# A change to a kernel

A Trainium2 kernel in raw Bass. Each change is traced through the code before it is run; then its result is given, and at the end why.

## The inputs

From the reference program:

~~~python
D_MODEL = 1024
BATCH = 1
SEQ = 256
DEPTH = 2
GRID_W = 64
N_MEM = 256
HEAD_DIM = 64
N_MIX_HEADS = D_MODEL // HEAD_DIM
ML_HEADS = (3 * N_MIX_HEADS) // 8
NA_HEADS = (N_MIX_HEADS - ML_HEADS) // 2
GLA_HEADS = N_MIX_HEADS - ML_HEADS - NA_HEADS
ML_DIM = ML_HEADS * HEAD_DIM
NA_DIM = NA_HEADS * HEAD_DIM
GLA_DK = HEAD_DIM // 2
GLA_KDIM = GLA_HEADS * GLA_DK
GLA_VDIM = GLA_HEADS * HEAD_DIM
D_MIX = ML_DIM + NA_DIM + GLA_VDIM
GLA_RANK = 16
GLA_TAU = 16.0
NA_KH_MAX = 8
NA_KW = 16
ML_CHUNK = 128
GLA_CHUNK = 64
X_HEADS = 4
X_HEAD_DIM = D_MODEL // X_HEADS
D_FF = ((8 * D_MODEL // 3 + 127) // 128) * 128
EPS = 1e-6
IN_SIZES = (ML_DIM, ML_DIM, ML_DIM, ML_DIM, 4 * ML_HEADS,
            NA_DIM, NA_DIM, NA_DIM,
            GLA_KDIM, GLA_KDIM, GLA_VDIM, GLA_VDIM, 2 * GLA_RANK)
IN_COLS = sum(IN_SIZES)
kernel_name = 'hybrid_mlstm_natten_gla_encoder'
~~~

The reference program's inputs, by name, type and shape:

~~~text
x: float32 [1, 256, 1024]
mem: float32 [1, 256, 1024]
mix_norm_g: float32 [2, 1024]
w_in: float32 [2, 1024, 3512]
ml_conv_w: float32 [2, 3, 768]
ml_conv_b: float32 [2, 768]
ml_gate_b: float32 [2, 4, 6]
ml_norm_g: float32 [2, 384]
na_rpb: float32 [2, 5, 15, 31]
gla_a_w2: float32 [2, 2, 16, 160]
gla_a_b: float32 [2, 2, 160]
gla_norm_g: float32 [2, 320]
w_out: float32 [2, 1024, 1024]
xattn_norm_g: float32 [2, 1024]
mem_norm_g: float32 [2, 1024]
w_xq: float32 [2, 1024, 1024]
w_xk: float32 [2, 1024, 1024]
w_xv: float32 [2, 1024, 1024]
w_xo: float32 [2, 1024, 1024]
ffn_norm_g: float32 [2, 1024]
w_up: float32 [2, 1024, 5632]
ffn_conv_w: float32 [2, 3, 2816]
ffn_conv_b: float32 [2, 2816]
w_down: float32 [2, 2816, 1024]
final_norm_g: float32 [1024]
~~~

## The kernel

This version passes the check below. Parts that the changes do not touch are left out, as marked.

~~~python
from contextlib import ExitStack
import concourse.bass as bass
from concourse import mybir
F32 = mybir.dt.float32
F32R = mybir.dt.float32r
ALU = mybir.AluOpType
ACT = mybir.ActivationFunctionType
AX = mybir.AxisListType
P = 128
DM, T, DEPTH = 1024, 256, 2
GW, DH = 64, 64
MLH, NAH, GLH = 6, 5, 5
ML, NA, GK, GV = MLH * DH, NAH * DH, GLH * 32, GLH * DH
TT, KT = T // P, DM // P
# ... lines 15 to 21 left out
FF = 2816
NP = FF // 256
# ... lines 24 to 40 left out
        for half in halves:
# ... lines 42 to 91 left out
def layer_events(l):
    j = []
    def job(name, bank, unit=None, at=l):
        j.append(((at, name), bank, unit and (at, unit)))
# ... lines 96 to 170 left out
        job(f"n3_{i}", 2 + i)
    if l + 1 < DEPTH:
        job("xk0", 0, "xk0", at=l + 1)
    for p in range(NP + 1):
        if p < NP:
            job(f"fa{p}", (6, 0)[p % 2], f"fa{p}")
            if p == 0 and l + 1 == DEPTH:
                job("row", 0)
            job(f"fg{p}", (7, 1)[p % 2], f"fg{p}")
# ... lines 180 to 186 stand in the diff
    NA_FILL[_l] = ((), (4,), (5,), (6,), (), (7,), ())
NA_OUT = (3, 5, 6)
NA_PAIRS = ((0, 1), (2, 3), (4,))
NA_K = range(3, 6)
XATTN = (("xq", 0), ("xq", 1), ("xq", 2), ("xs", 0), ("xs", 1), ("xq_begun", 3), ("xs", 2), ("xq", 3), ("xt", 0), ("xt", 1),
         ("xt", 2), ("xs", 3), ("xo_", 0), ("xo_", 1), ("xo_begun", 2), ("xt", 3), ("xo_", 2), ("xo_", 3))
def layer_drains(l):
    s, v = [], []
    s += ["xk1"] if l else []
# ... lines 196 to 216 left out
    v += [f"ga{i}" for i in (1, 2, 3, 0)] + [f"kv{i}" for i in range(2)]
    s += ["xv0_0"] + [f"go{i}" for i in range(4)] + ["xv0_1"]
    v += ["wo00", "wo01", "wo10", "wo11"]
    s += ["xv1_0", "xv1_1"]
    s += ["xs0", "xs1", "xs2", "xs3"]
    v += ["xq0", "xq1", "xq2", "xq3", "xt0", "xt1", "xt2", "xt3"]
    v += ["xw00", "xw01", "xw10", "xw11"]
    s = [(l, n) for n in s]
    s += [(l + 1, "xk0")] if l + 1 < DEPTH else []
# ... lines 226 to 232 stand in the diff
DONE = {n: i + 1 for i, (n, _, _) in enumerate(EVENTS) if n}
USED = {u: i + 1 for i, (_, _, u) in enumerate(EVENTS) if u}
assert len(USED) == U and len(DONE) == len(JOBS)
DRAIN = {}
for _e, _names in zip("AD", ([x for l in range(DEPTH) for x in layer_drains(l)[i]] for i in range(2))):
    for _i, _n in enumerate(_names):
        DRAIN[_n] = (_e, _i + 1)
BANK = dict(JOBS)
GROUPS = [(l, g) for l in range(DEPTH) for g in ("n1", "mem", "mx", "n2") + (("nmem",) if l + 1 < DEPTH else ()) + ("xo", "n3")]
# ... lines 242 to 250 left out
R_CW, R_CB, R_GB = 40, 58, 64
RA = 68
RB_W, RB_B, RB = 0, 66, 88
# ... lines 254 to 257 left out
def build(nc, a, out):
    with ExitStack() as ctx:
# ... lines 260 to 267 left out
        h = sb("h", [P, TT, DM])
        tmb = sb("tmb", [P, TT, DM])
# ... lines 270 to 287 left out
        fhi = sb("fhi", [P, 2, 2, T], F32R)
        flo = sb("flo", [P, 2, 2, T], F32R)
# ... lines 290 to 304 left out
        with ExitStack() as early:
            xvh = early.enter_context(nc.sbuf_tensor("xvh", [P, TT, DM], F32R))
            xvl = early.enter_context(nc.sbuf_tensor("xvl", [P, TT, DM], F32R))
        xk = sb("xk", [P, KT, T])
        xv = sb("xv", [P, TT, DM])
# ... lines 310 to 332 left out
        ss = sb("ss", [P, TT, 2])
        rt = sb("rt", [P, TT])
# ... lines 335 to 385 left out
        PAIR = {"n1": (xhi, xlo), "mem": (xhi, xlo), "mx": (yhi, ylo), "n2": (yhi, ylo), "nmem": (chi, clo), "prev_nmem": (chi, clo), "xo": (xhi, xlo),
# ... lines 387 to 399 left out
        te_done = sem("te_done")
        mix_lo_ready = sem("mix_lo_ready")
        squared = sem("squared")
        drained = {"A": sem("drained_act"), "D": sem("drained_dve")}
# ... lines 404 to 410 left out
        rstd_ready = sem("rstd_ready")
# ... lines 412 to 464 left out
        fin_ready = [sem(f"fin_ready{t}") for t in range(TT)]
        last_ready = sem("last_ready")
        stored = sem("stored")
        def is_filled(eng, l, name):
            eng.wait_ge(te_done, DONE[l, name])
        def is_used(eng, l, unit):
            eng.wait_ge(te_done, USED[l, unit])
        def is_drained(eng, l, name):
            e, i = DRAIN[l, name]
            eng.wait_ge(drained[e], i)
# ... lines 475 to 497 left out
        def _(sp):
# ... lines 499 to 521 left out
            for gu in range(U):
# ... lines 523 to 541 left out
                if name == "nva" and l == 0:
                    sp.wait_ge(memroot_ready, TT)
                    roots = a["mem_roots"]
                    for t in range(TT):
                        sp.dma_start(bass.AP(roots.tensor, roots.offset + t * P, [[1, P], [1, 1]]), rt[:, t:t + 1]).then_inc(memroot_out, 16)
# ... lines 547 to 621 left out
        def _(pe):
# ... lines 623 to 629 left out
            for l in range(DEPTH):
                def bank(name, *shape):
                    return bank_of(l, name, *shape)
                def free(name, at=l):
                    prev = before(at, name)
                    if prev:
                        is_drained(pe, *prev)
# ... lines 637 to 640 left out
                def split_mm(o, s_hi, s_lo, m_hi, m_lo, first, last):
                    mm(o, s_hi, m_hi, start=first, stop=False, skip_group_check=True)
                    mm(o, s_hi, m_lo, start=False, stop=False, skip_group_check=True)
                    return mm(o, s_lo, m_hi, start=False, stop=last, skip_group_check=True)
# ... lines 645 to 647 left out
                def fm_blocks(name, group, blocks, fresh=False, at=l, stepped=False, halves=0):
# ... lines 649 to 655 left out
                    hi, lo = weights(u, KT)
# ... lines 657 to 724 left out
                def tm_half(unit, half, names, n, group, fresh=False, tokens=(0, 1), ks=range(4), first=0, ends=3):
                    have((l, unit + half))
                    hi, lo = weights((l, unit + half), 4)
                    for t in tokens:
                        if half == "a" and ks[0] == first:
                            free(names[t])
                        for k in ks:
# ... lines 732 to 736 left out
                            way = from_the_end if unit in ("xv1", "xw1") and t == TT - 1 and kk == KT - 1 else (lambda v: v)
                            last = split_mm(way(bank(names[t])[:, 0:n]), x[0][:, s], x[1][:, s],
                                            way(hi[:, k, :]), way(lo[:, k, :]), kk == first, kk == KT - 1)
                        if (half == "b" or t == TT - 1) and k == ends:
                            last.then_inc(te_done, 1)
                def tm_alternating(unit, names, n, group, fresh):
# ... lines 743 to 753 left out
                    last.then_inc(te_done, 1)
# ... lines 755 to 762 left out
                def turn_tokens(group, t, src=tmb):
                    if src is h:
                        is_drained(pe, l, f"xw1{t}")
# ... lines 766 to 768 left out
                    for i in range(4):
                        for k in (i, i + 4):
                            last = nc.tensor.transpose(turned_bank(l, group, k)[:, t * P:(t + 1) * P], src[:, t, k * P:(k + 1) * P], ident[:])
                        if t == TT - 1:
                            last.then_inc(te_done, 1)
# ... lines 774 to 789 left out
                is_drained(pe, l, "mix")
                mm(bank("gp")[0:64, 0:T], perm[:, 0, :], gsb[:, :], start=True, stop=True, skip_group_check=True)
                mm(bank("gp")[64:P, 0:T], perm[:, 1, :], gsb[:, :], start=True, stop=True, skip_group_check=True).then_inc(te_done, 1)
# ... lines 793 to 798 left out
                for z in range(2):
                    for d in range(2):
                        r = slice(GATE_ROWS[z][d], GATE_ROWS[z][d] + 2 * RANK)
                        last = mm(bank(f"z{z}{d}")[:, 0:T], w2[r, :], gaT[r, :], start=True, stop=True, skip_group_check=True)
                        last.then_inc(te_done, 1)
# ... lines 804 to 812 left out
                last.then_inc(te_done, 1)
# ... lines 814 to 817 left out
                last.then_inc(te_done, 1)
                def ml_output(g):
                    is_drained(pe, l, f"mls{g}")
# ... lines 821 to 827 left out
                    last.then_inc(te_done, 1)
                for hh in range(MLH + 1):
                    if hh:
                        ml_output(hh - 1)
                    if hh < MLH and hh % 2 == 0:
# ... lines 833 to 835 left out
                        for jt in range(TT):
                            for x in range(2):
# ... lines 838 to 840 left out
                                if jt:
                                    last.then_inc(te_done, 1)
                    if hh < MLH:
                        fill(ML_FILL[hh])
                is_drained(pe, l, "nk")
                for hh in range(NAH + 2):
                    if hh in NA_OUT:
                        p = NA_OUT.index(hh)
                        is_drained(pe, l, f"nat{NA_PAIRS[p][-1]}")
# ... lines 850 to 857 left out
                        last.then_inc(te_done, 1)
                    if 1 <= hh <= NAH:
# ... lines 860 to 864 left out
                        last.then_inc(te_done, 1)
                    if hh < NAH and hh % 2 == 0:
# ... lines 867 to 869 left out
                        for b in range(4):
                            for n in both:
# ... lines 872 to 874 left out
                                if b == 3:
                                    last.then_inc(te_done, 1)
# ... lines 877 to 894 left out
                last.then_inc(te_done, 1)
# ... lines 896 to 899 left out
                last.then_inc(te_done, 1)
                for i in range(4):
                    free(f"ga{i}")
                for d in range(2):
                    for c in range(NCH):
                        for hh in (0, 1, 2, 3, 4):
# ... lines 906 to 910 left out
                            if (d, c) == (1, NCH - 1) and hh:
                                last.then_inc(te_done, 1)
                is_drained(pe, l, "kt1")
# ... lines 914 to 919 left out
                for j in range(3):
                    for hh in range(GLH):
                        for i in range(2):
# ... lines 923 to 928 left out
                            if j == 2 and hh == GLH - 1:
                                last.then_inc(te_done, 1)
# ... lines 931 to 948 left out
                for hh in (0, 4, 1, 2, 3):
# ... lines 950 to 952 left out
                    if hh:
                        last.then_inc(te_done, 1)
# ... lines 955 to 958 left out
                for i in range(4):
# ... lines 960 to 965 left out
                    last.then_inc(te_done, 1)
# ... lines 967 to 977 left out
                for kind, hh in XATTN:
                    if kind == "xq":
                        fm_alternating(f"xq{hh}", "n2", hh == 0, range(4 if ("xq_begun", hh) in XATTN else 0, KT))
                        continue
                    elif kind == "xq_begun":
                        fm_alternating(f"xq{hh}", "n2", False, range(4))
                        continue
                    elif kind == "xs":
                        pe.wait_ge(xk_lo_ready, 2 * l + hh // 2 + 1)
                        pe.wait_ge(xq_hi_ready, XH * l + hh + 1)
                        free(f"xs{hh}")
                        for i, (q, key) in enumerate(((xq_hi, xhi), (xq_hi, xlo), (xq_lo, xhi))):
                            if q is xq_lo:
                                is_drained(pe, l, f"xq{hh}")
# ... lines 992 to 995 left out
                    elif kind == "xt":
                        pe.wait_ge(xpn_ready, XH * l + hh + 1)
                        free(f"xt{hh}")
# ... lines 999 to 1001 left out
                    else:
# ... lines 1003 to 1005 left out
                        if not begun:
                            free(f"xo_{hh}")
                        for i, (value, share) in enumerate(((xvh, xpth), (xvl, xpth), (xvh, xptl))):
                            if kind == "xo_begun" and i or begun and not i:
                                continue
                            if share is xptl:
                                is_drained(pe, l, f"xt{hh}")
                            for f in range(2):
                                v = slice(hh * XD + f * P, hh * XD + (f + 1) * P)
# ... lines 1015 to 1017 left out
                    if kind != "xo_begun":
                        last.then_inc(te_done, 1)
# ... lines 1020 to 1025 left out
                for i in range(4):
                    free(f"n3_{i}")
                turn_tokens("n3", 0, tmb if l + 1 < DEPTH else h)
                if l + 1 < DEPTH:
                    fm_blocks("xk0", "nmem", [(1, 0, 4)], at=l + 1)
                turn_tokens("n3", 1, tmb if l + 1 < DEPTH else h)
                if l + 1 < DEPTH:
                    fm_blocks("xk0", "nmem", [(1, 4, KT)], at=l + 1)
                for p in range(NP + 1):
                    if p < NP:
                        if p == 0 and l + 1 == DEPTH:
                            fm_turned("fa0", "n3")
                            pe.wait_ge(inverse_ready, TT)
                            free("row")
                            for t in range(TT):
                                last = mm(bank("row")[:, t * P:(t + 1) * P], rt[:, t:t + 1].broadcast_to([P, P]), ident[:], start=True, stop=True,
                                          skip_group_check=True)
                            last.then_inc(te_done, 1)
                            fm_unit("fg0", "n3")
                        else:
                            fm_unit(f"fa{p}", "n3", p == 0)
                            fm_unit(f"fg{p}", "n3", stepped=p == 0)
                    if p:
                        g = p - 1
                        u = l, f"fd{g}"
                        have(u)
                        pe.wait_ge(flo_ready, NP * l + g + 1)
                        hi, lo = weights(u, 2)
# ... lines 1054 to 1064 stand in the diff
                                last.then_inc(te_done, 1)
        @block.scalar
        def _(act):
            A = nc.scalar.activation
            nlink = [0]
            def link(ins):
                nlink[0] += 1
                ins.then_inc(act_chain, 1)
                act.wait_ge(act_chain, nlink[0])
            def drain(ins):
                ins.then_inc(drained["A"], 1)
            def table(f):
                A(spare[:, :], eps[:, :], f)
            def square(t, n, junk=tmb):
                c = slice(512 * n, 512 * n + 512)
                link(A(junk[:, t, c], h[:, t, c], ACT.Square, accum_out=ss[:, t, n:n + 1]))
                if n == 0:
                    link(A(ss[:, t, 0:1], ss[:, t, 0:1], ACT.Identity, scale=1.0 / DM, bias=eps[:, :]))
                else:
                    A(rt[:, t:t + 1], ss[:, t, 1:2], ACT.Sqrt, scale=1.0 / DM, bias=ss[:, t, 0:1]).then_inc(rstd_ready, 1)
            def square_all(src, t, junk=tmb):
                link(A(junk[:, t, :], src[:, t, :], ACT.Square, accum_out=ss[:, t, 0:1]))
                A(rt[:, t:t + 1], ss[:, t, 0:1], ACT.Sqrt, scale=1.0 / DM, bias=eps[:, :]).then_inc(rstd_ready, 1)
# ... lines 1088 to 1097 left out
            table(ACT.Sqrt)
# ... lines 1099 to 1101 left out
            A(rt[:, 1:2], ss[:, 1, 0:1], ACT.Sqrt, scale=1.0 / DM, bias=eps[:, :]).then_inc(rstd_ready, 1)
            for l in range(DEPTH):
                pcol = pcols[:, l, :]
                def bank(name, *shape):
                    return bank_of(l, name, *shape)
                def split_hi(unit):
                    hi_upto(l, unit)
                def turned(group, gcol):
                    for k in range(KT):
                        is_filled(act, l, f"{group}_{k % 4}")
                        if k >= 4:
                            lo_is(act, l, group, k - 4)
                        A(PAIR[group][0][:, k, :], turned_bank(l, group, k), ACT.Copy, scale=pcol[:, gcol + k:gcol + k + 1]
                          ).then_inc(xhi_ready, 1)
                def memory_hi(group, at, ks):
                    for k in ks:
                        A(PAIR[group][0][:, k, :], memT[:, k, :], ACT.Copy, scale=pcols[:, at, R_MN + k:R_MN + k + 1]).then_inc(xhi_ready, 1)
                def take_xk(at, j):
                    is_filled(act, at, f"xk{j}")
                    drain(A(xk[:, 2 * j:2 * j + 2, :], bank_of(at, f"xk{j}", 2, T), ACT.Copy))
                def take(nm):
                    is_filled(act, l, nm)
                    b = bank(nm)
                    b2T = bank(nm, 2, T)
                    if nm == "gk":
                        drain(A(gk[:, 0, :], b2T[:, 0, :], ACT.Copy))
                    elif nm == "nq":
                        A(by_column(naq[:, 0, :]), by_row(b2T[:, 0, :]), ACT.Copy, scale=DH ** -0.5)
                        drain(A(by_column(naq[:, 1, :]), by_row(b2T[:, 1, :]), ACT.Copy, scale=DH ** -0.5))
                    elif nm == "nk":
                        drain(A(nak[:, 0:2, :], b2T, ACT.Copy))
                    elif nm[0] == "o":
                        drain(A(eo[:, int(nm[-1]), :], b[:, 0:ML], ACT.Tanh, scale=0.5))
                    elif nm[:2] == "gg":
                        t = int(nm[-1])
                        A(gg[:, t, :], b[:, 0:GV], ACT.Copy)
                        drain(A(eg[:, t, :], b[:, 0:GV], ACT.Tanh, scale=0.5))
                    else:
                        drain(A((nav if nm[:2] == "nv" else gv)[:, int(nm[-1]), :], b[:, 0:GV], ACT.Copy))
# ... lines 1141 to 1144 left out
                else:
                    for t, n in ((0, 0), (0, 1), (1, 0)):
                        is_drained(act, l - 1, f"fd_{2 * n + t}")
                        square(t, n)
                    split_hi("mix")
                    is_drained(act, l - 1, "fd_3")
# ... lines 1151 to 1161 left out
                drain(A(gq[:, 0, :], bank("gq", 2, T)[:, 0, :], ACT.Copy, scale=32 ** -0.5))
                split_hi("nqk4")
                def conv(i):
                    is_filled(act, l, f"qk{i}")
                    for f in range(2):
                        j = 2 * i + f
                        last = A(qk[:, j, :], bank(f"qk{i}", 2, T)[:, f, :], ACT.Identity,
                                 scale=pcol[:, R_CW + 6 + j:R_CW + 7 + j], bias=pcol[:, R_CB + j:R_CB + j + 1])
# ... lines 1170 to 1177 left out
                drain(A(gk[0:32, 1, :], b[64:96, 0:T], ACT.Copy))
# ... lines 1179 to 1185 left out
                drain(A(nak[0:64, 2, :], b[64:128, 0:T], ACT.Copy))
# ... lines 1187 to 1189 left out
                for z in range(2):
                    for d in range(2):
                        is_filled(act, l, f"z{z}{d}")
                        drain(A(zs[:, 2 * d + z, :], bank(f"z{z}{d}")[:, 0:T], ACT.Identity,
                                bias=pcol[:, R_GB + 2 * d + z:R_GB + 2 * d + z + 1]))
# ... lines 1195 to 1202 left out
                A(gE[:, :], gE[:, :], ACT.Ln, bias=ones[0:64, 0:1]).then_inc(gln_ready, 1)
                A(zb, zb, ACT.Ln, bias=ones[:, 0:1]).then_inc(zl_ready, 1)
                conv(2)
                def silu_tanh(i):
                    is_drained(act, l, f"qk{i}")
                    A(qe[:, 2 * i:2 * i + 2, :], qk[:, 2 * i:2 * i + 2, :], ACT.Tanh, scale=0.5).then_inc(tanh_ready, 1)
# ... lines 1209 to 1211 left out
                for t in range(TT):
                    is_filled(act, l, f"v{t}")
                    drain(A(mv[:, t, :, 0:DH], bank(f"v{t}")[:, 0:ML].rearrange("p (h d) -> p h d", d=DH), ACT.Copy))
                split_hi("nk")
                is_drained(act, l, "gt")
# ... lines 1217 to 1220 left out
                for hh in range(MLH + 1):
                    if hh < MLH:
                        if hh:
                            act.wait_ge(decayed_ready, (MLH - 1) * l + hh)
                        else:
                            is_drained(act, l, "mlb0")
                        A(E[:, hh % 2, :], E[:, hh % 2, :], ACT.Exp).then_inc(e_ready, 1)
                    if hh:
                        g = hh - 1
                        is_filled(act, l, f"mlo{g}")
                        drain(A(hraw[:, :, :, g, :], bank(f"mlo{g}")[:, 0:260].rearrange("p (t d e) -> p t d e", t=TT, d=2), ACT.Copy))
                    if hh < MLH:
                        for i, nm in enumerate(ML_FILL[hh]):
# ... lines 1234 to 1237 left out
                            if hh == MLH - 1 and i == 0:
                                act.wait_ge(bc_ready, l + 1)
                                is_drained(act, l, f"mls{hh}")
                                A(b1[:], zc, ACT.Exp, scale=1.0 / 16).then_inc(eb_ready, 1)
                                A(b3[:], zc, ACT.Exp, scale=-1.0 / 16).then_inc(eb_ready, 1)
                            take(nm)
                split_hi("xk2" if l else "xk0")
                for hh in range(NAH + 2):
# ... lines 1246 to 1250 left out
                    if 1 <= hh <= NAH:
                        is_filled(act, l, f"nat{hh - 1}")
                        drain(A(npt[:, (hh - 1) % 2], bank(f"nat{hh - 1}", 4, P)[:, 0:2, :], ACT.Copy))
                    if hh < NAH and hh % 2 == 0:
                        for n in range(hh, min(hh + 2, NAH)):
                            is_drained(act, l, f"nas{n}")
                            for u in range(2):
                                last = A(np_[:, n % 2, u, :], np_[:, n % 2, u, :], ACT.Exp, scale=-1.0,
                                         bias=nmax[:, 2 * n + u:2 * n + u + 1], accum_out=nsum[:, 2 * n + u:2 * n + u + 1])
# ... lines 1260 to 1274 left out
                def head_root(v, i):
                    act.wait_ge(hsum_ready, 2 * l + i)
                    A(v, v, ACT.Sqrt, scale=1.0 / DH, bias=eps[:, :]).then_inc(hroot_ready, 1)
# ... lines 1278 to 1281 left out
                drain(A(xv[:, 0, 0:512], bank("xv0_0"), ACT.Copy))
                for i in range(4):
                    is_filled(act, l, f"go{i}")
                    if i:
                        drain(A(glh[:, :, i, :], bank(f"go{i}")[:, 0:P].rearrange("p (t d) -> p t d", t=TT), ACT.Copy))
                    else:
                        drain(A(glh[:, :, 0:GLH:4, :], bank("go0")[:, 0:2 * P].rearrange("p (g t d) -> p t g d", g=2, t=TT), ACT.Copy))
                split_hi("wo0a")
                is_filled(act, l, "xv0_1")
                drain(A(xv[:, 1, 0:512], bank("xv0_1"), ACT.Copy))
                head_root(hs[:, 12:22], 2)
                split_hi("wo0b")
                for k in MIXED_K:
# ... lines 1295 to 1297 left out
                    r, hi, _ = mixed(k)
                    A(hi, turned_bank(l, "mx", k)[r, :], ACT.Copy, scale=pcol[r, R_MG + k:R_MG + k + 1]).then_inc(xhi_ready, 3 if k == 5 else 1)
                split_hi("wo1b")
                for t in range(TT):
                    is_drained(act, l, f"wo0{t}")
# ... lines 1303 to 1305 left out
                for t in range(TT):
                    is_drained(act, l, f"wo1{t}")
# ... lines 1308 to 1310 left out
                drain(A(xv[:, 0, 512:1024], bank("xv1_0"), ACT.Copy))
                turned("n2", R_XN)
                is_filled(act, l, "xv1_1")
                drain(A(xv[:, 1, 512:1024], bank("xv1_1"), ACT.Copy))
# ... lines 1315 to 1320 left out
                def queries_hi(i):
                    is_filled(act, l, f"xq{i}")
                    A(xq_hi[:, 2 * i:2 * i + 2, :], bank(f"xq{i}", 2, T), ACT.Copy, scale=XD ** -0.5).then_inc(xq_hi_ready, 1)
                def soft(hh):
                    act.wait_ge(xmax_ready, XH * l + hh + 1)
                    for t in range(TT):
                        last = A(xp[:, hh, t, :], bank(f"xs{hh}", TT, T)[:, t, :], ACT.Exp,
                                 bias=nmax[:, 2 * hh + t:2 * hh + t + 1], accum_out=nsum[:, 2 * hh + t:2 * hh + t + 1])
                    drain(last)
# ... lines 1330 to 1332 left out
                def values_hi():
                    act.wait_ge(xk_lo_ready, 2 * l + 2)
                    for t in range(TT):
                        A(xvh[:, t, :], xv[:, t, :], ACT.Copy).then_inc(xv_hi_ready, 1)
                def head_hi(hh):
                    is_filled(act, l, f"xo_{hh}")
# ... lines 1339 to 1366 left out
                table(ACT.Sqrt)
                split_hi("xw1b")
                for t in range(TT):
                    is_drained(act, l, f"xw0{t}")
                    square(t, 0)
# ... lines 1372 to 1374 left out
                for t in range(TT):
                    if t and l + 1 == DEPTH:
                        turned("n3", R_FN)
                    is_drained(act, l, f"xw1{t}")
                    square(t, 1)
# ... lines 1380 to 1383 left out
                for p in range(NP):
                    split_hi(f"fg{p}")
                    split_hi(f"fd{p - 1}" if p else "fa1")
# ... lines 1387 to 1390 left out
                    else:
                        is_filled(act, l, f"fa{p}")
                    for f in range(2):
                        j = 2 * p + f
                        last = A(fy[:, p % 2, f, :], bank(f"fa{p}", 2, T)[:, f, :], ACT.Identity,
                                 scale=pcol[:, RA + RB_W + 22 + j:RA + RB_W + 23 + j], bias=pcol[:, RA + RB_B + j:RA + RB_B + j + 1])
                    last.then_inc(fconv_ready, 1)
                    split_hi((f"fa{p + 1}" if p else "fg1") if p + 1 < NP else f"fd{p}")
                    is_drained(act, l, f"fa{p}")
                    A(fy[:, p % 2], fy[:, p % 2], ACT.Gelu_apprx_tanh).then_inc(gelu_ready, 1)
                    is_drained(act, l, f"fg{p}")
                    A(fhi[:, p % 2], fu[:, p % 2], ACT.Copy).then_inc(fhi_ready, 1)
                table(ACT.Sqrt)
                if l + 1 < DEPTH:
# ... lines 1405 to 1412 stand in the diff
            act.dma_start(out[P:2 * P, 0:512], tmb[:, 1, 0:512]).then_inc(stored, 16)
        @block.vector
        def _(dve):
            V = nc.vector
            ts, tt, stt = V.tensor_scalar, V.tensor_tensor, V.scalar_tensor_tensor
            dve.wait_ge(const_ready, 2)
            for half in range(2):
                q = slice(64 * half, 64 * half + 64)
                V.tensor_copy(unit_row[q, :], ident[q, q])
            nlink = [0]
            def link(ins):
                nlink[0] += 1
                ins.then_inc(dve_chain, 1)
                dve.wait_ge(dve_chain, nlink[0])
            def drain(ins):
                ins.then_inc(drained["D"], 1)
            nroot = [0]
            def root_ready(t):
                nroot[0] += 1
                dve.wait_ge(rstd_ready, nroot[0])
            def inverse_root(t):
                root_ready(t)
                link(V.reciprocal(rt[:, t:t + 1], rt[:, t:t + 1]))
            def normed(t):
                inverse_root(t)
                ts(tmb[:, t, :], h[:, t, :], rt[:, t:t + 1], None, ALU.mult).then_inc(xn_ready, 1)
            nlo = [0]
            def lo_upto(l, unit):
                while nlo[0] <= UNIT[l, unit]:
                    gu = nlo[0]
                    if gu == UNIT[0, "mix"]:
# ... lines 1444 to 1446 left out
                        continue
                    dve.wait_ge(hi_done, gu + 1)
                    tt(weight(wlo, gu), raw[:, gu % RING, 0:SIZE[gu]], weight(whi, gu), ALU.subtract).then_inc(lo_done, 1)
                    nlo[0] += 1
            for l in range(DEPTH):
                pcol = pcols[:, l, :]
                def bank(name, *shape):
                    return bank_of(l, name, *shape)
                def split_lo(unit):
                    lo_upto(l, unit)
                def turned(group, gcol):
                    hi, lo = PAIR[group]
                    for k in range(KT):
                        hi_is(dve, l, group, k)
                        ins = stt(lo[:, k, :], turned_bank(l, group, k), pcol[:, gcol + k:gcol + k + 1], hi[:, k, :],
                                  ALU.mult, ALU.subtract)
                        ins.then_inc(xlo_ready, 1)
                def half_lo(unit, i):
# ... lines 1465 to 1467 left out
                    c = slice(i * SIZE[gu] // 2, (i + 1) * SIZE[gu] // 2)
                    ins = tt(weight(wlo, gu)[:, c], raw[:, gu % RING, c], weight(whi, gu)[:, c], ALU.subtract)
# ... lines 1470 to 1474 left out
                def memory_lo(group, at, ks):
                    hi, lo = PAIR[group]
                    for k in ks:
                        hi_is(dve, l, group, k)
                        stt(lo[:, k, :], memT[:, k, :], pcols[:, at, R_MN + k:R_MN + k + 1], hi[:, k, :], ALU.mult, ALU.subtract
                            ).then_inc(xlo_ready, 1)
                def added(name, n, t):
                    is_filled(dve, l, f"{name}{n}{t}")
                    hh = h[:, t, n * 512:(n + 1) * 512]
                    drain(tt(hh, hh, bank(f"{name}{n}{t}"), ALU.add))
                if l == 0:
                    dve.wait_ge(tok_in[1], 16)
                    V.tensor_tensor_reduce(tmb[:, 1, :], h[:, 1, :], h[:, 1, :], 1.0, 0.0, ALU.mult, ALU.add, ss[:, 1, 0:1]).then_inc(squared, 1)
# ... lines 1488 to 1499 left out
                def conv(i):
# ... lines 1501 to 1510 left out
                    drain(ins)
# ... lines 1512 to 1516 left out
                drain(V.tensor_copy(gF[:, :], bank("gp")[64:P, 0:T]))
                is_drained(dve, l, "gp")
# ... lines 1519 to 1523 left out
                is_drained(dve, l, "z11")
                stt(zb, zs[:], -1.0, zs[:], ALU.mult, ALU.min).then_inc(zb_ready, 1)
                if l == 0:
                    dve.wait_ge(mem_in, 16 * TT)
                    for t in range(TT):
                        root_ready(t)
                        V.reciprocal(rt[:, t:t + 1], rt[:, t:t + 1]).then_inc(memroot_ready, 1)
# ... lines 1531 to 1544 left out
                tt(gsplit[64:128, :], gA[:, :], gsplit[0:64, :], ALU.subtract).then_inc(scan_ready, 1)
                def silu(i):
                    dve.wait_ge(tanh_ready, 3 * l + i + 1)
                    y = qk[:, 2 * i:2 * i + 2, :]
                    stt(y, qe[:, 2 * i:2 * i + 2, :], 1.0, y, ALU.add, ALU.mult).then_inc(qk_ready, 1)
# ... lines 1550 to 1553 left out
                drain(V.tensor_copy(gt[:].rearrange("p t k c -> p (t k) c"), bank("gt", 4, P)[:, :, 0:64]))
                is_drained(dve, l, "gt")
                def decayed():
                    dve.wait_ge(eb_ready, 2 * l + 2)
                    is_drained(dve, l, "gk")
# ... lines 1559 to 1568 left out
                def heads_sum(a, b):
                    is_drained(dve, l, f"mlo{b - 1}")
# ... lines 1571 to 1582 left out
                for hh in range(MLH):
# ... lines 1584 to 1597 left out
                    else:
                        drain(last)
# ... lines 1600 to 1610 left out
                    drain(stt(w[:, 512:768], s[:, 1, :], sc, e[:, 512:768], ALU.mult, ALU.mult))
# ... lines 1612 to 1616 left out
                    if hh == 1:
# ... lines 1618 to 1620 left out
                        V.tensor_tensor_scan(bc[:, 1023:511:-1], reset[:], la[:, 1023:511:-1], 0.0, ALU.mult, ALU.add).then_inc(bc_ready, 1)
                    if hh == 3 and l == 0:
                        dve.wait_ge(memT_in, 16)
                        dve.wait_ge(memrow_in, 16)
                        tt(memT[:], memT[:], memrow.rearrange("p (o t) -> p o t", o=1).broadcast_to([P, KT, T]), ALU.mult).then_inc(memn_ready, 1)
                    if hh == 2:
# ... lines 1627 to 1629 left out
                        tt(bt[:], bt[:], inside, ALU.min).then_inc(bias_ready, 1)
# ... lines 1631 to 1653 left out
                def heads_lo(p):
                    dve.wait_ge(na_hi_ready, 3 * l + p + 1)
                    r = slice(0, 64 * len(NA_PAIRS[p]))
                    drain(tt(by_row(yna_lo[r, p, :]), by_column(bank(f"nao{p}")[r, 0:T]), by_row(yna_hi[r, p, :]), ALU.subtract))
                for hh in range(NAH + 2):
                    if hh < NAH and hh % 2 == 0:
                        if hh == 0:
                            dve.wait_ge(bias_ready, l + 1)
                        for n in range(hh, min(hh + 2, NAH)):
# ... lines 1663 to 1667 left out
                            drain(last)
# ... lines 1669 to 1697 left out
                drain(V.tensor_copy(ktx[:].rearrange("p a b c -> p (a b c)"), bank("kt0")))
                is_filled(dve, l, "kt1")
                drain(V.tensor_copy(kty[:].rearrange("p a b c -> p (a b) c"), bank("kt1", 4, P)[:, :, 0:32]))
                heads_lo(2)
                for i in (1, 2, 3, 0):
# ... lines 1703 to 1706 left out
                    drain(last)
# ... lines 1708 to 1728 left out
                is_drained(dve, l, "go3")
# ... lines 1730 to 1732 left out
                for k in MIXED_K:
                    hi_is(dve, l, "mx", k)
                    r, hi, lo = mixed(k)
# ... lines 1736 to 1750 left out
                def keys_lo(i):
                    dve.wait_ge(xk_hi_ready, 2 * l + i + 1)
                    ks = slice(4 * i, 4 * i + 4)
                    tt(xlo[:, ks, :], xk[:, ks, :], xhi[:, ks, :], ALU.subtract).then_inc(xk_lo_ready, 1)
                def queries_lo(i):
                    dve.wait_ge(xq_hi_ready, 4 * l + i + 1)
                    ks = slice(2 * i, 2 * i + 2)
                    drain(stt(xq_lo[:, ks, :], bank(f"xq{i}", 2, T), XD ** -0.5, xq_hi[:, ks, :], ALU.mult, ALU.subtract))
# ... lines 1759 to 1761 left out
                def shares(g):
                    is_drained(dve, l, f"xs{g}")
# ... lines 1764 to 1767 left out
                def values_lo(t):
                    dve.wait_ge(xv_hi_ready, TT * l + t + 1)
                    tt(xvl[:, t, :], xv[:, t, :], xvh[:, t, :], ALU.subtract).then_inc(xv_lo_ready, 1)
                def turned_lo(hh):
                    dve.wait_ge(xpt_hi_ready, XH * l + hh + 1)
                    drain(tt(xptl[:, hh].rearrange("p a b -> p (a b)"), bank(f"xt{hh}"), xpth[:, hh].rearrange("p a b -> p (a b)"), ALU.subtract))
                def head_lo(hh):
                    hi_is(dve, l, "xo", 2 * hh + 1)
                    tt(xlo[:, 2 * hh:2 * hh + 2, :], bank(f"xo_{hh}", 2, T), xhi[:, 2 * hh:2 * hh + 2, :], ALU.subtract).then_inc(xlo_ready, 2)
# ... lines 1777 to 1820 left out
                if l + 1 == DEPTH:
                    for t in range(TT):
                        root_ready(t)
                        V.reciprocal(rt[:, t:t + 1], rt[:, t:t + 1]).then_inc(inverse_ready, 1)
                def rescale(name):
                    b = bank(name, 2, T)
                    return tt(b, b, row.rearrange("p (o t) -> p o t", o=1).broadcast_to([P, 2, T]), ALU.mult)
                for p in range(NP):
                    split_lo(f"fg{p}")
                    split_lo(f"fd{p - 1}" if p else "fa1")
                    if l + 1 == DEPTH:
                        if p == 0:
                            is_filled(dve, l, "row")
                            drain(V.tensor_copy(row, bank("row")[:, 0:T]))
                            is_drained(dve, l, "row")
                        is_filled(dve, l, f"fa{p}")
                        rescale(f"fa{p}").then_inc(rescaled, 1)
                    dve.wait_ge(fconv_ready, NP * l + p + 1)
                    y = fy[:, p % 2]
                    b = bank(f"fa{p}", 2, T)
                    for f in range(2):
                        c = RA + RB_W + 2 * p + f
                        ins = stt(y[:, f, 1:T], b[:, f, 0:T - 1], pcol[:, c:c + 1], y[:, f, 1:T], ALU.mult, ALU.add)
                    link(ins)
                    for f in range(2):
                        c = RA + RB_W + 44 + 2 * p + f
                        ins = stt(y[:, f, 0:T - 1], b[:, f, 1:T], pcol[:, c:c + 1], y[:, f, 0:T - 1], ALU.mult, ALU.add)
                    drain(ins)
                    split_lo((f"fa{p + 1}" if p else "fg1") if p + 1 < NP else f"fd{p}")
                    dve.wait_ge(gelu_ready, NP * l + p + 1)
                    is_filled(dve, l, f"fg{p}")
                    if l + 1 == DEPTH:
                        link(rescale(f"fg{p}"))
                    drain(tt(fu[:, p % 2], bank(f"fg{p}", 2, T), y, ALU.mult))
                    dve.wait_ge(fhi_ready, NP * l + p + 1)
                    tt(flo[:, p % 2], fu[:, p % 2], fhi[:, p % 2], ALU.subtract).then_inc(flo_ready, 1)
                if l + 1 < DEPTH:
                    lo_upto(l + 1, "gq")
                def with_gain(t, n):
                    c = slice(512 * n, 512 * n + 512)
                    is_drained(dve, l, f"fd_{2 * n + t}")
# ... lines 1862 to 1867 stand in the diff
                    if l + 1 == DEPTH and t == 0:
                        dve.wait_ge(gfin_in, 16)
                        with_gain(0, n).then_inc(gained_ready, 1)
                    elif l + 1 == DEPTH and n == 0:
                        root_ready(0)
                        V.reciprocal(rt[:, 0:1], rt[:, 0:1]).then_inc(gained_ready, 1)
                        dve.wait_ge(gained_ready, 3)
                        ts(tmb[:, 0, 0:512], tmb[:, 0, 0:512], rt[:, 0:1], None, ALU.mult).then_inc(fin_ready[0], 1)
                if l + 1 < DEPTH:
                    normed(0)
# ... lines 1878 to 1884 stand in the diff
                    dve.wait_ge(gained_ready, 5)
                    is_drained(dve, l, "fd_3")
                    stt(tmb[:, 1, 512:1024], h[:, 1, 512:1024], rt[:, 1:2], gfin[:, 512:1024], ALU.mult, ALU.mult).then_inc(fin_ready[1], 1)
_INS = ["x", "mem", "w_in", "ml_gate_b", "gla_a_w2", "w_out", "w_xq", "w_xk", "w_xv", "w_xo", "w_up", "w_down", "final_norm_g"]
def parameter_columns(inputs, np):
    v = np.ones((DEPTH, RA + RB, P), np.float32)
    for name, r, n in (("mix_norm_g", R_MIX, 8), ("xattn_norm_g", R_XN, 8), ("mem_norm_g", R_MN, 8), ("ffn_norm_g", R_FN, 8),
                       ("ml_norm_g", R_MG, 3), ("ml_conv_w", R_CW, 18), ("ml_conv_b", R_CB, 6),
                       ("ffn_conv_w", RA + RB_W, 66), ("ffn_conv_b", RA + RB_B, 22)):
# ... lines 1894 to 1909 left out
def kernel(**inputs):
# ... lines 1911 to 1928 left out
    out = nc.dram_tensor("out", (T, DM), F32, kind="ExternalOutput").ap()
# ... lines 1930 to 1932 left out
~~~

## The check

Each version is built for the chip and then run in the instruction-level simulator with its race detector on. The run must end, and the outputs must be finite and agree with the reference within bounds. A version can fail by a data race, a semaphore race, a deadlock, NaN or inf, wrong values, a read of memory that it has not written, or a refusal by the build. The simulator fills memory that was never written with NaN and refuses most reads of bytes that still belong to an earlier tile.

## Change 1, to the kernel above

~~~diff
--- before.py
+++ after.py
@@ -180,7 +180,9 @@
         if 0 < p < NP:
             used(f"fd{p - 1}")
     for i in (0, 2, 1, 3):
-        job(f"fd_{i}", 2 + i, f"fd{NP - 1}" if i == 3 else None)
+        if i == 3 and l + 1 == DEPTH:
+            job("fd_3a", 5)
+        job(f"fd_{i}", 0 if i == 3 and l + 1 == DEPTH else 2 + i, f"fd{NP - 1}" if i == 3 else None)
     return j
 NA_FILL = {0: ((), (0, 1), (2, 3), (4, 5), (6,), (7,), ())}
 for _l in range(1, DEPTH):
@@ -226,7 +228,7 @@
     v += ["row"] if l + 1 == DEPTH else []
     for p in range(NP):
         v += [f"fa{p}", f"fg{p}"]
-    v += [f"fd_{i}" for i in (0, 2, 1, 3)]
+    v += [f"fd_{i}" for i in (0, 2, 1)] + (["fd_3a"] if l + 1 == DEPTH else []) + ["fd_3"]
     return s, [(l, n) for n in v]
 EVENTS = [e for l in range(DEPTH) for e in layer_events(l)]
 JOBS = [(n, b) for n, b, _ in EVENTS if n]
@@ -1054,11 +1056,20 @@
                         for i in (0, 2, 1, 3):
                             n, t = i // 2, i % 2
                             if g == 0:
-                                free(f"fd_{i}")
+                                free("fd_3a" if i == 3 and l + 1 == DEPTH else f"fd_{i}")
+                            if i == 3 and g == NP - 1 and l + 1 == DEPTH:
+                                free("fd_3")
+                                for half in range(2):
+                                    w = slice(512 + 256 * half, 768 + 256 * half)
+                                    for k in range(2):
+                                        last = split_mm(bank(("fd_3a", "fd_3")[half])[:, 0:256], fhi[:, g % 2, k, P:T], flo[:, g % 2, k, P:T],
+                                                        hi[:, k, w], lo[:, k, w], half == 1 and k == 0, k == 1)
+                                    last.then_inc(te_done, 1)
+                                continue
                             for k in range(2):
                                 s = slice(t * P, t * P + P)
                                 way = from_the_end if i == 3 and k == 1 else (lambda v: v)
-                                last = split_mm(way(bank(f"fd_{i}")), fhi[:, g % 2, k, s], flo[:, g % 2, k, s],
+                                last = split_mm(way(bank("fd_3a" if i == 3 and l + 1 == DEPTH else f"fd_{i}")), fhi[:, g % 2, k, s], flo[:, g % 2, k, s],
                                                 way(hi[:, k, n * 512:(n + 1) * 512]), way(lo[:, k, n * 512:(n + 1) * 512]),
                                                 g == 0 and k == 0, g == NP - 1 and k == 1)
                             if g == NP - 1 or i == 3:
@@ -1405,8 +1416,16 @@
                     hi_upto(l + 1, "xk1")
             for t in range(TT):
                 for n in range(2):
-                    is_drained(act, DEPTH - 1, f"fd_{2 * n + t}")
-                    square(t, n, xv)
+                    if t and n:
+                        is_drained(act, DEPTH - 1, "fd_3a")
+                        link(A(xv[:, 1, 512:768], h[:, 1, 512:768], ACT.Square, accum_out=ss[:, 1, 1:2]))
+                        link(A(ss[:, 1, 0:1], ss[:, 1, 1:2], ACT.Identity, scale=1.0 / DM, bias=ss[:, 1, 0:1]))
+                        is_drained(act, DEPTH - 1, "fd_3")
+                        link(A(xv[:, 1, 768:1024], h[:, 1, 768:1024], ACT.Square, accum_out=ss[:, 1, 1:2]))
+                        A(rt[:, 1:2], ss[:, 1, 1:2], ACT.Sqrt, scale=1.0 / DM, bias=ss[:, 1, 0:1]).then_inc(rstd_ready, 1)
+                    else:
+                        is_drained(act, DEPTH - 1, f"fd_{2 * n + t}")
+                        square(t, n, xv)
             act.wait_ge(gained_ready, 5)
             A(tmb[:, 1, 0:512], tmb[:, 1, 0:512], ACT.Copy, scale=rt[:, 1:2]).then_inc(last_ready, 1)
             act.wait_ge(last_ready, 1)
@@ -1862,6 +1881,14 @@
                     return tt(tmb[:, t, c], h[:, t, c], gfin[:, c], ALU.mult)
                 for i in (0, 2, 1, 3):
                     n, t = i // 2, i % 2
+                    if i == 3 and l + 1 == DEPTH:
+                        is_filled(dve, l, "fd_3a")
+                        drain(tt(h[:, 1, 512:1024], h[:, 1, 512:1024], bank("fd_3a"), ALU.add))
+                        ts(tmb[:, 0, 512:1024], tmb[:, 0, 512:1024], rt[:, 0:1], None, ALU.mult).then_inc(fin_ready[0], 1)
+                        is_filled(dve, l, "fd_3")
+                        is_drained(dve, l, "fd_3a")
+                        drain(tt(h[:, 1, 768:1024], h[:, 1, 768:1024], bank("fd_3")[:, 0:256], ALU.add))
+                        continue
                     is_filled(dve, l, f"fd_{i}")
                     hh = h[:, t, n * 512:(n + 1) * 512]
                     drain(tt(hh, hh, bank(f"fd_{i}"), ALU.add))
@@ -1878,7 +1905,6 @@
                     lo_upto(l + 1, "mix")
                     normed(1)
                 else:
-                    ts(tmb[:, 0, 512:1024], tmb[:, 0, 512:1024], rt[:, 0:1], None, ALU.mult).then_inc(fin_ready[0], 1)
                     with_gain(1, 0).then_inc(gained_ready, 1)
                     root_ready(1)
                     V.reciprocal(rt[:, 1:2], rt[:, 1:2]).then_inc(gained_ready, 1)
~~~

### Trace

1. The diff in order.
 - `layer_events`: for the last layer only, a new job `fd_3a` on bank 5. `fd_3` moves from bank 5 to bank 0 and keeps the unit `fd{NP-1}`.
 - `layer_drains`: the DVE list ends `fd_0, fd_2, fd_1, fd_3a, fd_3` in the last layer and is unchanged in layer 0.
 - PE: tile i == 3 accumulates in `fd_3a`. At g = 10 it is cut into two 256-column halves, the second going to `fd_3`, with two `te_done` increments.
 - ACT tail: the (1,1) square is split into columns 512:768 and 768:1024; it touches `ss[:,1,0:2]`, `rt[:,1]`, `xv` and `act_chain`.
 - DVE: the `fd_3` add becomes two adds into `h[:,1,...]`, with the `fin_ready[0]` multiply between them.
 - DVE: the old place of that multiply is removed.

2. Event counts. NP = 2816 // 256 = 11, so g runs from 0 to 10. For g = 0 to 9 the old condition `if g == NP - 1 or i == 3` still gives one increment at i = 3, which is the `used(f"fd{p - 1}")` event for p = 1 to 10. At g = 10, i = 0, 2, 1 give one each. Then the half loop runs `last.then_inc(te_done, 1)` twice, and `continue` skips the old increment. The events are `fd_0, fd_2, fd_1, fd_3a, fd_3`: five against five, in the same order. Names stay unique, so `len(DONE) == len(JOBS)` holds, and the unit is attached once, so `len(USED) == U` holds. In layer 0 every condition is false and four events remain.

3. Drain counts. DVE drains in the loop `(0, 2, 1, 3)`; at i = 3 it drains the 512-wide add and then the 256-wide add. The list has `fd_3a` before `fd_3`, so each index matches its instruction. Layer 0 keeps the order 0, 2, 1, 3. Other printed users of `fd_3` are `is_drained(act, l - 1, "fd_3")`, which names layer 0, and the last DVE `is_drained(dve, l, "fd_3")`, which now means the later add.

4. Bank 5. `free("fd_3a")` at g = 0 asks for the predecessor on bank 5. The last printed job on it is `n3_3` (2 + 3), as it was for `fd_3`. The fa and fg jobs use 6, 0, 7 and 1. The body of `before` is left out, but its use with `JOBS` order is the same here as for every other name.

5. Bank 0. Could PE overwrite an fa tile that is still being read? Odd p goes to bank 0: `fa1, fa3, ..., fa9`. `fa10` is on bank 6 and `fg10` on 7. So the job before `fd_3` is `fa9`. Its drain is on the last shifted `stt` of p = 9, which follows `dve.wait_ge(fconv_ready, NP * l + p + 1)`, so ACT's read is also finished. The `rescale` write to that bank comes before it. `free("fd_3")` waits for this, and `flo_ready` for g = 10 already implies that DVE has passed p = 9. There is neither a conflict nor a cycle.

6. Accumulation. In `split_mm` the start flag is `half == 1 and k == 0`. For half 0 the matmuls add to columns 0:256 of bank 5, whose bits were set at g = 0 by the full-width group. For half 1 the first matmul starts bank 0 and the other five add. By the Trainium skill's PSUM page a start clears the bits of its own bank only, so bank 5's partial sum is untouched. Columns 256:512 of bank 5 then hold g = 0 to 9, and bank 0 holds g = 10 for the same columns.

 The weights are `w` = 512:768 and 768:1024, within the 1024 columns of `hi`. The moving/stationary slice `P:T` equals the old `s` for t = 1. The reversed k = 1 matmuls for g < 10 reverse output and weights together, so the columns agree.

7. Columns 256:512 of `fd_3a` never receive a matmul with stop set. Is reading them legal? The same PSUM page says that setting `last_mm` has no observable effect and that a synchronised read of a partial sum is allowed. Every matmul here passes `skip_group_check=True`. The read is synchronised by `is_filled(dve, l, "fd_3a")`, whose increment comes after all g <= 9 matmuls and after half 0; matmuls complete in program order.

8. Does DVE's read of bank 5 collide with PE? After the `fd_3a` increment PE writes only bank 0. While PE works on half 0 in bank 5, DVE can be reading bank 2, 4 or 3 for `fd_0`, `fd_2`, `fd_1`. Before `is_filled(dve, l, "fd_3")` nothing reads bank 0. The banks are distinct throughout.

9. The sums in `h`. The first add writes `h[:,1,512:1024]`, the second reads and writes 768:1024. Same-engine order is not enough for that read by the skill's VectorE page, but `is_drained(dve, l, "fd_3a")` waits for the first add's own increment. ACT's first Square reads 512:768 after `fd_3a`, disjoint from the second add's 768:1024; its second Square waits for `fd_3`. Nothing overlaps unordered.

10. The root. `square(1,0)` leaves `ss0 = s/DM + eps`. Then `ss1` is the sum over 512:768, and Identity gives `ss0 = ss1/DM + ss0`. The output overwrites its own [P,1] bias: could that be stale or raced? The earlier write of `ss0` is linked, and this is one element per partition within one instruction, so the old value is read before the new one exists. It is linked before the next Square rewrites `ss1`, which in turn is linked before Sqrt. Does `accum_out` restart each time? `ss` is reused across phases by the unchanged `square`, with no clearing in it, so an overwrite is what that code needs. The result is sqrt of the full mean plus eps. `rstd_ready` is still incremented once for token 1, so `root_ready(1)` keeps its count. The junk writes to `xv[:,1,512:1024]` cover the old range.

11. The moved multiply reads `rt[:,0]` and `tmb[:,0,512:1024]`. At i = 1 DVE already ran `dve.wait_ge(gained_ready, 3)`, which covers both gains and the reciprocal. So its inputs are complete at i = 3. It still makes the second increment of `fin_ready[0]`, after the one on 0:512. The remaining tail gives `gained_ready` 4 and 5, as ACT and DVE expect. The SP stores are left out, but the meaning and order of the increments are unchanged.

12. Waiting order. ACT's token 0 root needs `fd_0` and `fd_2`; DVE reaches `root_ready(0)` after draining `fd_1`. ACT's token 1 root needs `fd_3`, which DVE drains before `root_ready(1)`. PE's only new wait is on `fa9`. No cycle arises.

13. Weighing: counts, banks, bits and the split sum all close. The riskiest new access is the 512-wide read of `fd_3a` whose upper half is a partial sum in an unstopped group; `is_filled(dve, l, "fd_3a")` orders it and the second add completes it. A small doubt remains over unseen helpers and how the simulator treats the open group. The forecast is a pass.

Verdict before the run: it passes the check (chance of passing: 88 in 100).

### Result

The version passed the check.

## Why change 1 passed

A near version failed with a data race:

~~~text
PsumBankConflict: PSUM bank conflict (core 0): DVE READ(bank5) and the earlier PE WRITE(bank5) both use PSUM bank 5, partitions 0-31, and nothing orders them: the earlier instruction is PE instruction #5977 and engine DVE is only synchronized with PE instructions through #5971.
Prior Instruction I-7225 :  PE Matmult out=[dt.float32@bank5_set+256:[[512, 128], [1, 256]]] in=[dt.float32r@whi_set+6144:[[6528, 128], [1, 256]], dt.float32r@flo_set+384:[[1024, 128], [1, 128]]] start_tensor_calc=False stop_tensor_calc=True tile_size=(128, 128) tile_position=(0, 0)  update:S[te_done]++1
[cut]
~~~

From that version to this one:

~~~diff
--- before.py
+++ after.py
@@ -183,5 +183,5 @@
         if i == 3 and l + 1 == DEPTH:
             job("fd_3a", 5)
-        job(f"fd_{i}", 2 + i, f"fd{NP - 1}" if i == 3 else None)
+        job(f"fd_{i}", 0 if i == 3 and l + 1 == DEPTH else 2 + i, f"fd{NP - 1}" if i == 3 else None)
     return j
 NA_FILL = {0: ((), (0, 1), (2, 3), (4, 5), (6,), (7,), ())}
@@ -1059,9 +1059,10 @@
                                 free("fd_3a" if i == 3 and l + 1 == DEPTH else f"fd_{i}")
                             if i == 3 and g == NP - 1 and l + 1 == DEPTH:
+                                free("fd_3")
                                 for half in range(2):
-                                    c, w = slice(256 * half, 256 * half + 256), slice(512 + 256 * half, 768 + 256 * half)
+                                    w = slice(512 + 256 * half, 768 + 256 * half)
                                     for k in range(2):
-                                        last = split_mm(bank("fd_3")[:, c], fhi[:, g % 2, k, P:T], flo[:, g % 2, k, P:T],
-                                                        hi[:, k, w], lo[:, k, w], False, k == 1)
+                                        last = split_mm(bank(("fd_3a", "fd_3")[half])[:, 0:256], fhi[:, g % 2, k, P:T], flo[:, g % 2, k, P:T],
+                                                        hi[:, k, w], lo[:, k, w], half == 1 and k == 0, k == 1)
                                     last.then_inc(te_done, 1)
                                 continue
@@ -1069,5 +1070,5 @@
                                 s = slice(t * P, t * P + P)
                                 way = from_the_end if i == 3 and k == 1 else (lambda v: v)
-                                last = split_mm(way(bank(f"fd_{i}")), fhi[:, g % 2, k, s], flo[:, g % 2, k, s],
+                                last = split_mm(way(bank("fd_3a" if i == 3 and l + 1 == DEPTH else f"fd_{i}")), fhi[:, g % 2, k, s], flo[:, g % 2, k, s],
                                                 way(hi[:, k, n * 512:(n + 1) * 512]), way(lo[:, k, n * 512:(n + 1) * 512]),
                                                 g == 0 and k == 0, g == NP - 1 and k == 1)
@@ -1883,8 +1884,9 @@
                     if i == 3 and l + 1 == DEPTH:
                         is_filled(dve, l, "fd_3a")
-                        drain(tt(h[:, 1, 512:768], h[:, 1, 512:768], bank("fd_3")[:, 0:256], ALU.add))
+                        drain(tt(h[:, 1, 512:1024], h[:, 1, 512:1024], bank("fd_3a"), ALU.add))
                         ts(tmb[:, 0, 512:1024], tmb[:, 0, 512:1024], rt[:, 0:1], None, ALU.mult).then_inc(fin_ready[0], 1)
                         is_filled(dve, l, "fd_3")
-                        drain(tt(h[:, 1, 768:1024], h[:, 1, 768:1024], bank("fd_3")[:, 256:512], ALU.add))
+                        is_drained(dve, l, "fd_3a")
+                        drain(tt(h[:, 1, 768:1024], h[:, 1, 768:1024], bank("fd_3")[:, 0:256], ALU.add))
                         continue
                     is_filled(dve, l, f"fd_{i}")
~~~

The easiest place to break was the early read of the last tile: DVE adds the first part into `h` while PE still computes the second half. In the near version both halves lay in `bank("fd_3")[:, c]`, bank 5. The message names the PE write at `bank5_set+256`, with `flo_set+384` (k = 1, tokens P:T) and stop True: the last matmul of half 1. It is #5977, while DVE was synchronized only through #5971, six matmuls earlier. One half is 2 × 3 = 6 matmuls, so #5971 is likely the last of half 0, the `fd_3a` increment. The columns were disjoint, the bank was not. The rule comes from the message and from the PSUM page: engines must be kept apart by bank × quadrant, not by address.

Here `bank(("fd_3a", "fd_3")[half])[:, 0:256]` with `job(f"fd_{i}", 0 ...` sends half 1 to bank 0, so after the `fd_3a` increment PE writes nothing more in bank 5. `free("fd_3")` orders bank 0 behind its earlier tile. The start flag `half == 1 and k == 0` opens bank 0 afresh. DVE takes all 512 columns of bank 5, whose upper half holds g = 0 to 9, then adds bank 0 for g = 10 after `is_drained(dve, l, "fd_3a")`.

The trace in hindsight. The forecast was right. Step 8 decided it, with steps 5 and 6: separate banks, the wait on `fa9`, and a start that clears only bank 0.

Step 8 has one false sentence: "Before `is_filled(dve, l, "fd_3")` nothing reads bank 0." ACT and DVE read `fa9` and earlier odd fa tiles there, as step 5 itself says; the true fact is that nothing reads it between `free("fd_3")` and that wait.

The pass settles, for the checker, the unstopped group of step 7 and the in-place bias and accumulator restart of step 10, which had rested on inference. Steps 4 and 5 leaned on the unprinted body of `before`, and step 11 on SP stores that are left out. A chip run of this version: not run.

To carry over. When a matmul tile is cut so that another engine can read one part early, check that PE's later writes go to another PSUM bank (or quadrant), since disjoint columns of one bank still conflict. Then check that the new bank is freed first and that its first matmul starts the group.
